# A change to a kernel

A Trainium2 kernel in raw Bass for eight cores. Each change is traced through the code before it is run; then its result is given, and at the end why.

## The inputs

From the reference program:

~~~python
D_MODEL = 1024
BATCH = 1
SEQ = 1024
DEPTH = 1
CONV_CH = D_MODEL
CONV_WIDTH = 31
HEAD_DIM = 128
HEADS_PER_GROUP = 4
ATTN_GROUPS = ((128, 1), (512, 4), (2048, 16))
N_GROUPS = len(ATTN_GROUPS)
N_ATTN_HEADS = HEADS_PER_GROUP * N_GROUPS
ATTN_WIDTH = N_ATTN_HEADS * HEAD_DIM
ATTN_OUT_WIDTH = HEADS_PER_GROUP * HEAD_DIM
BLOCK = 128
D_FF = 2816
EPS = 1e-6
IN_WIDTH = 2 * CONV_CH + 3 * ATTN_WIDTH + 2 * D_MODEL
kernel_name = "hybrid_conformer_dilated_attn_block"
_drawn_inputs = setup_inputs
def setup_inputs(seed: int = 0) -> dict:
    key = jax.random.key(seed)
    ks = jax.random.split(key, 24)
    def w(k, shape, fan_in):
        return jax.random.normal(k, shape, jnp.float32) * (fan_in ** -0.5)
    def gain(k, shape):
        return 1.0 + 0.02 * jax.random.normal(k, shape, jnp.float32)
    def small(k, shape):
        return 0.02 * jax.random.normal(k, shape, jnp.float32)
    Lr = DEPTH
    return {
        "x": jax.random.normal(ks[0], (BATCH, SEQ, D_MODEL), jnp.float32),
        "ffn1_norm": gain(ks[1], (Lr, D_MODEL)),
        "ffn1_w_gate": w(ks[2], (Lr, D_MODEL, D_FF), D_MODEL),
        "ffn1_w_up": w(ks[3], (Lr, D_MODEL, D_FF), D_MODEL),
        "ffn1_w_down": w(ks[4], (Lr, D_FF, D_MODEL), D_FF),
        "mix_norm": gain(ks[5], (Lr, D_MODEL)),
        "w_in": w(ks[6], (Lr, D_MODEL, IN_WIDTH), D_MODEL),
        "conv_dw_kernel": w(ks[7], (Lr, CONV_WIDTH, CONV_CH), CONV_WIDTH),
        "conv_dw_bias": small(ks[8], (Lr, CONV_CH)),
        "conv_ln_gain": gain(ks[9], (Lr, CONV_CH)),
        "conv_ln_bias": small(ks[10], (Lr, CONV_CH)),
        "conv_w_out": w(ks[11], (Lr, CONV_CH, D_MODEL), CONV_CH),
        "attn_w_out": w(ks[12], (Lr, ATTN_OUT_WIDTH, D_MODEL), ATTN_OUT_WIDTH),
        "w_o": w(ks[13], (Lr, D_MODEL, D_MODEL), D_MODEL),
        "ffn2_norm": gain(ks[14], (Lr, D_MODEL)),
        "ffn2_w_gate": w(ks[15], (Lr, D_MODEL, D_FF), D_MODEL),
        "ffn2_w_up": w(ks[16], (Lr, D_MODEL, D_FF), D_MODEL),
        "ffn2_w_down": w(ks[17], (Lr, D_FF, D_MODEL), D_FF),
        "final_norm": gain(ks[18], (D_MODEL,)),
    }
def setup_inputs(seed=0):
    import zlib
    import numpy as np
    out = dict(_drawn_inputs(seed))
    spreads = {}
    factors = {'ffn1_norm': 6.014,
     'mix_norm': 6.257,
     'conv_dw_bias': 34.26,
     'conv_ln_gain': 172.755,
     'conv_ln_bias': 177.68,
     'ffn2_norm': 28.902,
     'final_norm': 24.284}
    for name, (base, spread) in spreads.items():
        noise = np.random.default_rng([zlib.crc32(name.encode()), seed]).standard_normal(out[name].shape)
        drawn = base * np.exp(spread * noise) if base else spread * noise
        out[name] = __import__('jax').numpy.asarray(drawn.astype(out[name].dtype))
    for name, factor in factors.items():
        out[name] = (out[name] * factor).astype(out[name].dtype)
    return out
~~~

## The kernel

This version passes the check below. Parts that the changes do not touch are left out, as marked.

~~~python
from contextlib import ExitStack
import numpy as np
import concourse.bass as bass
from concourse import mybir
F32 = mybir.dt.float32
F32R = mybir.dt.float32r
ALU = mybir.AluOpType
ACT = mybir.ActivationFunctionType
AXX = mybir.AxisListType.X
CORES = 8
P = 128
SEQ = 1024
D_MODEL = 1024
KT = D_MODEL // P
# ... lines 15 to 18 left out
SLOTS = 4
GROUPS = 3
DILATION = (1, 4, 16)
SCALE = float(P) ** -0.5
EPS = 1e-6
MASKED = 1e30
WINDOW = 2 * P
OWN = 3 * P
TOKENS = 704
PART = TOKENS // 2
NEAR = 320
NEAR_EACH = 192
CONV_FROM = 48
# ... lines 32 to 43 stand in the diff
GRANULE = 512
RING = 10
STAGE = 7
# ... lines 47 to 49 left out
for _c, _n in enumerate(CHUNKS):
    for _i in range(_n):
        G_TILE.append(_g)
        D_TILE.append(len(LOADS))
        _w = STAGE if _c else 4
        LOADS.append((_g, _w))
# ... lines 56 to 109 left out
SLAB = 1024
# ... lines 111 to 137 left out
BANK_USES, B_TILE, B_UP, B_DOWN = [], [], [], []
# ... lines 139 to 162 left out
Q_UNIT, Q_T_UNIT, K_UNIT = (0, 1, 3), (2, 4, 5), 6
LAST_PIECES = ((0, 384), (384, 768), (768, 1024))
FROM_ACT = 384
LAST_FEATURES = 4 * (len(FF2) - 1)
def build_block(nc, first_in, x_in, w_slabs, taps_in, consts, slopes_in, dists, final_gain, out):
    with ExitStack() as ctx:
        def alloc(name, shape, dt=F32, scope=ctx):
            return scope.enter_context(nc.sbuf_tensor(name, shape, dt))
# ... lines 171 to 175 left out
        taps = alloc("taps", [P, KT * TAPS])
        const = alloc("const", [P, N_CONST])
        ident = const[:, C_IDENT:C_IDENT + P]
# ... lines 179 to 187 stand in the diff
        neg_max = alloc("neg_max", [P, SLOTS])
        denom = alloc("denom", [P, SLOTS])
        row_sq = alloc("row_sq", [P, 2, 3])
        row_rstd = alloc("row_rstd", [P, 2])
        with ExitStack() as model:
            h_hi = alloc("h_hi", [P, KT, TOKENS], F32R, model)
            h_lo = alloc("h_lo", [P, KT, TOKENS], F32R, model)
            t_hi = alloc("t_hi", [P, 3, 4, PART], F32R, model)
            t_lo = alloc("t_lo", [P, 3, 4, PART], F32R, model)
        with ExitStack() as opening:
            alloc("h_first", [P, 2 * KT * TOKENS], F32, opening)
            squares1 = alloc("squares1", [P, KT, TOKENS], F32, opening)
        with ExitStack() as attention:
            p_t = alloc("p_t", [P, KEYS], F32, attention)
            gates = alloc("gates", [P, 2, D_MODEL], F32, attention)
            a_hi = alloc("a_hi", [P, SLOTS, P], F32R, attention)
            a_lo = alloc("a_lo", [P, SLOTS, P], F32R, attention)
            n_hi = alloc("n_hi", [P, KT, P], F32R, attention)
            n_lo = alloc("n_lo", [P, KT, P], F32R, attention)
            late_raw = alloc("late_raw", [P, 2, 2 * SLAB], F32, attention)
            alloc("attention_rest", [P, 2 * KT * TOKENS - KEYS - 2 * D_MODEL - 2 * SLOTS * P - 2 * KT * P - 4 * SLAB], F32,
                  attention)
            v_tok = [alloc(f"v_tok{g}", [P, BLOCKS[g], SLOTS * P], F32, attention) for g in range(GROUPS)]
            x_own = alloc("x_own", [P, D_MODEL], F32, attention)
# ... lines 212 to 218 stand in the diff
            alloc("attention_place", [P, 2 * KT * TOKENS - 6 * SLAB], F32, second)
            f2_hi = alloc("f2_hi", [P, FT, P], F32R, second)
            f2_lo = alloc("f2_lo", [P, FT, P], F32R, second)
            alloc("x_own_place", [P, sum(BLOCKS) * SLOTS * P + D_MODEL - 2 * FT * P], F32, second)
            later_raw = alloc("later_raw", [P, 2 * SLAB], F32, second)
        alloc("h_place", [P, 2 * KT * TOKENS + 24 * PART])
        with ExitStack() as ffn1:
            x_and_norms = alloc("x_and_norms", [P, N_VEC + KT * TOKENS], F32, ffn1)
            vec = x_and_norms[:, 0:N_VEC]
            x_t = x_and_norms[:, N_VEC:].rearrange("p (k t) -> p k t", k=KT)
            first_load = x_and_norms[:, 0:N_VEC + TOKENS]
            f_hi = alloc("f_hi", [P, max(CHUNKS), TOKENS], F32R, ffn1)
# ... lines 231 to 233 left out
            acc = alloc("acc", [P, TOKENS], F32, ffn1)
            half_sum = acc[:, :].rearrange("p (h t) -> p h t", h=2)
        with ExitStack() as mixer:
            alloc("norms_place", [P, N_VEC], F32, mixer)
            with ExitStack() as convolution:
                z = alloc("z", [P, KT, 2, CONV_EACH], F32, convolution)
            with ExitStack() as squares:
                y_square = alloc("y_square", [P, KT, P], F32, squares)
            alloc("z_place", [P, KT, 2, CONV_EACH], F32, mixer)
            with ExitStack() as gating:
                u_gate = alloc("u_gate", [P, 2, 2 * CONV_EACH], F32, gating)
                u_val = alloc("u_val", [P, 2, 2 * CONV_EACH], F32, gating)
# ... lines 246 to 251 stand in the diff
            q_t = [alloc(f"q_t{g}", [P, SLOTS, P], F32, mixer) for g in range(GROUPS)]
            own_hi = alloc("own_hi", [P, KT, P], F32R, mixer)
            own_lo = alloc("own_lo", [P, KT, P], F32R, mixer)
        with ExitStack() as last:
            alloc("norms_kept", [P, N_VEC], F32, last)
            mix_a = alloc("mix_a", [P, D_MODEL], F32, last)
            x2 = mix_a
            mix = alloc("mix", [P, D_MODEL], F32, last)
# ... lines 260 to 266 stand in the diff
            h2_lo = alloc("h2_lo", [P, KT, P], F32R, last)
        ps = ctx.enter_context(nc.psum_tensor("ps", [P, 8, 512], F32))
        def pair(b):
# ... lines 270 to 272 left out
        def bank(n):
            return ps[:, (n + BANK_FROM) % 8, :]
        def parts(ap):
            return ap.rearrange("p (h t) -> p h t", h=2)
        def conv_columns(ap):
            return ap[:, NEAR:TOKENS].rearrange("p (s j) -> p s j", s=2)[:, :, CONV_FROM:NEAR_EACH]
# ... lines 279 to 282 left out
        SET_A, SET_B = (7, 0, 1), (2, 3, 4)
        SCORE_BANKS = (SET_A, SET_A, SET_B, SET_A)
        WEIGHT_BANKS = (SET_A, SET_B, SET_A, SET_B)
# ... lines 286 to 305 left out
        slab_rounded, slab_split, slab_used = sem("slab_rounded"), sem("slab_split"), sem("slab_used")
# ... lines 307 to 320 left out
        v_ready, v_made, k_ready, k_made = sem("v_ready"), sem("v_made"), sem("k_ready"), sem("k_made")
        own_made = sem("own_made")
        q_ready, q_made, q_turned, q_t_made = sem("q_ready"), sem("q_made"), sem("q_turned"), sem("q_t_made")
# ... lines 324 to 328 left out
        scores_ready, biased, max_made, max_negated = (
            sem("scores_ready"), sem("biased"), sem("max_made"), sem("max_negated"))
        exp_made, denom_inverted, p_ready = sem("exp_made"), sem("denom_inverted"), sem("p_ready")
        p_turned, p_t_made = sem("p_turned"), sem("p_t_made")
        o_ready, a_rounded, a_ready = sem("o_ready"), sem("a_rounded"), sem("a_ready")
# ... lines 334 to 344 left out
        down2_ready, most_added, x3_made, gained, out_stored = (
            sem("down2_ready"), sem("most_added"), sem("x3_made"), sem("gained"), sem("out_stored"))
# ... lines 347 to 352 stand in the diff
                return flat(raw[:, 4 * n:4 * n + 4, :])
            if n < N_RAW + 2:
# ... lines 355 to 362 left out
        def raw_slab(s):
            return raw_slot(s // 2)[:, s % 2 * SLAB:(s % 2 + 1) * SLAB]
# ... lines 365 to 393 left out
        def _(sp):
# ... lines 395 to 400 left out
            for d in range(1, N_LOADS):
# ... lines 402 to 406 left out
                if d >= 2:
                    sp.wait_ge(granule_split, sum(LOADS[d - 2]))
# ... lines 409 to 419 left out
            for d in range(N_DMAS):
                if d < N_RAW:
                    sp.wait_ge(granule_split, sum(LOADS[min(N_LOADS - 2 + d, N_LOADS - 1)]))
                else:
                    if d == EXTRA_FROM[0]:
                        sp.wait_ge(v_ready, sum(BLOCKS))
                    if d == EXTRA_FROM[1]:
                        sp.wait_ge(scores_ready, SLOTS * GROUPS)
                    if d == EXTRA_FROM[2]:
                        sp.wait_ge(o_ready, SLOTS)
# ... lines 430 to 441 left out
            sp.dma_start(out[:, FROM_ACT:D_MODEL], mix[:, FROM_ACT:D_MODEL]).then_inc(out_stored, 16)
            sp.wait_ge(out_stored, 32)
        @block.gpsimd
        def _(pool):
# ... lines 446 to 460 left out
            for i in range(KT):
                pool.wait_ge(u_gated, i + 1)
                pool.wait_ge(u_scaled, 2 * i + 2)
                p.tensor_tensor(z[:, i].rearrange("p s j -> p (s j)"), u_val[:, i % 2], u_gate[:, i % 2],
                                ALU.mult).then_inc(z_made, 1)
            pool.wait_ge(o_ready, SLOTS)
            pool.wait_ge(gates_ready, 4)
            pool.dma_start(gain_row[:, :], final_gain.to_broadcast([P, D_MODEL])).then_inc(gain_loaded, 16)
        @block.tensor
        def _(pe):
# ... lines 471 to 476 left out
            def cols(k, width=P):
                return slice(k * width, (k + 1) * width)
            def opened(s, first, before=1):
                first.then_inc(slab_used if s else granule_used, before)
            def wait_bank(b):
                if b >= 8:
                    what, n = BANK_USES[b - 8]
# ... lines 484 to 486 left out
            def both_parts(b, g, k, moving, start, stop):
                hi, lo = w_hi[:, g % RING, cols(k)], w_lo[:, g % RING, cols(k)]
                m_hi, m_lo = moving
                dst = [pair(b)[:, h] for h in range(2)]
# ... lines 491 to 537 left out
            def product(dst, g, n, start, stop):
# ... lines 539 to 541 left out
                for k in range(4):
                    hi, lo = w_hi[:, g % RING, cols(k)], w_lo[:, g % RING, cols(k)]
# ... lines 544 to 593 left out
            def value_slab(g, j, banks):
                s = S_V[g][j]
                pe.wait_ge(slab_split, s + 1)
                for kk in range(2):
                    k = 2 * j + kk
# ... lines 599 to 605 stand in the diff
                            opened(s, first)
                        if k == KT - 1:
                            end.then_inc(v_ready, 1)
# ... lines 609 to 612 left out
            statistics(1, lambda h: bank(4 + h)[:, 0:PART]).then_inc(mean_ready, 1)
            for d in range(KT):
                end = pe.transpose(bank(6 + d // 4)[:, cols(d % 4)], x_t[:, d, OWN:OWN + P], ident)
            end.then_inc(x_turned, 1)
            value_slab(2, 2, (0, 1, 2, 3))
            for i in range(KT):
                for w in range(2):
# ... lines 620 to 628 left out
                    for k in range(KT):
                        first, end = products(two(bank(b)[:, 0:2 * CONV_EACH]), weights(s, cols(k)),
                                              (conv_columns(h_hi[:, k]), conv_columns(h_lo[:, k])), k == 0, k == KT - 1)
                        if k == 0:
                            opened(s, first)
# ... lines 634 to 640 stand in the diff
                elif n < 8:
                    pe.wait_ge(v_made, n - 4 + 1)
                else:
                    wait_read(*UNITS[n - 8])
            def queries(g):
                wait_unit(Q_UNIT[g])
                for j in range(4):
                    s = S_Q[g] + j
                    pe.wait_ge(slab_split, s + 1)
                    for kk in range(2):
                        k = 2 * j + kk
                        first, end = products(bank(4 + Q_UNIT[g]), (own_hi[:, k], own_lo[:, k]),
# ... lines 653 to 656 left out
            def turn_queries(g):
                pe.wait_ge(q_made, g + 1)
                wait_unit(Q_T_UNIT[g])
# ... lines 660 to 678 left out
            for g in (2, 1, 0):
                for m in range(SLOTS):
# ... lines 681 to 683 left out
            def channel_mean(done):
                src = y if done is y_mean_ready else y_square
                for i in range(KT):
                    end = pe.matmul(bank(LN_BANK)[:, 0:P], mean_ones, src[:, i, :], start=(i == 0), stop=(i == KT - 1))
                end.then_inc(done, 1)
# ... lines 689 to 706 stand in the diff
                if m == 3:
                    pe.wait_ge(y_rooted, 1)
                if m >= 2:
                    pe.wait_ge(a_ready, m - 1)
                for n in range(KEYS // P):
                    end = pe.transpose(bank(WEIGHT_BANKS[m][n // 4])[:, cols(n % 4)], s_buf[m % 2][:, cols(n)], ident)
                    if n % 4 == 3 or n == KEYS // P - 1:
# ... lines 714 to 727 stand in the diff
                    first, end = products(bank(banks[h]), left, weights(s, cols(h, 512)), start, stop)
                    if h == 0:
                        opened(s, first)
                    if stop:
                        end.then_inc(done, 1)
            def gate_slabs(w, first, end):
                if first == 0:
                    if w:
                        pe.wait_ge(gates_kept, 2)
                    else:
                        pe.wait_ge(v_made, sum(BLOCKS))
                for k in range(first, end):
                    rows_slab(S_GATES + w * KT + k, (own_hi[:, k], own_lo[:, k]), GATE_BANKS, k == 0, k == KT - 1, gates_ready)
            pe.wait_ge(k_made, SLOTS * GROUPS - 2)
# ... lines 742 to 747 left out
            pe.wait_ge(v_made, BLOCKS[2] + 1)
# ... lines 749 to 753 left out
            attend(0)
            turn_weights(1)
            gate_slabs(0, 4, 6)
# ... lines 757 to 763 stand in the diff
            gate_slabs(1, 0, 2)
            pe.wait_ge(y_squared, 1)
            channel_mean(y_var_ready)
            attend(2)
            gate_slabs(1, 2, 3)
            turn_weights(3)
# ... lines 770 to 776 stand in the diff
            def turn_mixed(j):
                pe.wait_ge(mixed, j + 1)
                if j >= 2:
                    pe.wait_ge(m_ready, j - 1)
                for i in range(2):
                    end = pe.transpose(quarter(TURN_BANK[j])[:, cols(i)], mix[:, cols(2 * j + i)], ident)
# ... lines 783 to 885 left out
        def _(act):
# ... lines 887 to 889 left out
            a.activation(row_rstd[:, 0:1], eps[:, :], ACT.Copy).then_inc(table_loaded, 1)
# ... lines 891 to 897 left out
            def split_to(g):
                while ops_done[0] < len(F_OPS) and F_OPS[ops_done[0]][2] < g:
# ... lines 900 to 910 left out
                    a.activation(ringed(w_hi, first, n, wide), staged(d, at, n, wide), ACT.Copy).then_inc(granule_rounded, n)
                    ops_done[0] += 1
            def split_until(n):
                split_to(G_END)
                for s in range(done[0], min(n, N_SLABS)):
# ... lines 916 to 921 left out
                    a.activation(ring_slab(w_hi, s), raw_slab(s), ACT.Copy).then_inc(slab_rounded, 1)
# ... lines 923 to 947 left out
            a.activation(parts(rstd[:, :]), pair(B_TILE[0] + 4), ACT.Sqrt, bias=eps[:, :]).then_inc(rooted, 1)
            def round_form(n):
                a.activation(form_hi(n), form_temp(n), ACT.Copy).then_inc(form_rounded, 1)
            def round_hidden1(i):
                act.wait_ge(hid_made, i + 1)
                a.activation(f_hi[:, i - FIRST_TILE[chunk_of(i)]], hid, ACT.Copy).then_inc(f_rounded, 1)
# ... lines 954 to 980 left out
            for c, n in enumerate(CHUNKS):
                for i in range(max(PLAIN, FIRST_TILE[c]), FIRST_TILE[c] + n):
# ... lines 983 to 990 left out
                    a.activation(gbuf[:, first_part], part_bank(B_TILE[i] + 1), ACT.Copy).then_inc(p1_kept, 1)
# ... lines 992 to 1011 left out
            for h in range(2):
                a.activation(x_own[:, h * 512:(h + 1) * 512], bank(6 + h), ACT.Copy).then_inc(x_own_made, 1)
# ... lines 1014 to 1025 left out
            act.wait_ge(token_made, len(TOKEN_BLOCKS))
            keep_values(2, 0)
            def keep_queries(g):
# ... lines 1029 to 1032 left out
                else:
                    act.wait_ge(z_made, KT)
                a.activation(q_tok[:, g % 2], bank(4 + Q_UNIT[g]), ACT.Copy,
# ... lines 1036 to 1043 stand in the diff
            keep_queries(2)
            keep_turned_queries(1)
            at_slab(S_K[2])
            keep_turned_queries(2)
            for g in (2, 1, 0):
                for m in range(SLOTS):
# ... lines 1050 to 1054 left out
            def normalise(m):
                act.wait_ge(denom_inverted, m + 1)
# ... lines 1057 to 1070 stand in the diff
            normalise(0)
            at_slab(S_V[1][3])
            keep_values(1, 4)
# ... lines 1074 to 1099 left out
            a.activation(ln_rstd[:, :], bank(LN_BANK)[:, 0:P], ACT.Sqrt, bias=eps[:, :]).then_inc(y_rooted, 1)
# ... lines 1101 to 1110 left out
            a.activation(n_hi[:, :, :], y[:, :, :], ACT.Copy).then_inc(n_rounded, 1)
# ... lines 1112 to 1114 left out
            for j in range(4):
                at_slab(S_CONV + 2 * j + 3)
                act.wait_ge(m_turned, j + 1)
                a.activation(m_hi[:, 2 * j:2 * j + 2, :], quarter(TURN_BANK[j]).rearrange("p (i t) -> p i t", i=2),
                             ACT.Copy).then_inc(m_rounded, 1)
            def row_squares(n, i, lo, hi):
                if n or i:
                    act.wait_ge(row_squared, 2 * n + i)
                a.activation(sq_row[:, 0:hi - lo], x2[:, lo:hi], ACT.Square, accum_out=row_sq[:, n, i:i + 1]).then_inc(
# ... lines 1124 to 1146 left out
            def round_hidden(n):
                tiles = FF2[n] // P
                act.wait_ge(f2_turned, n + 1)
                a.activation(f2_hi[:, 4 * n:4 * n + tiles, :],
                             bank(TURN_BANK[n % 2])[:, 0:FF2[n]].rearrange("p (i t) -> p i t", i=tiles),
                             ACT.Copy).then_inc(f2_rounded, 1)
# ... lines 1153 to 1171 left out
            a.activation(mix[:, 0:FROM_ACT], mix[:, 0:FROM_ACT], ACT.Copy, scale=row_rstd[:, 1:2]).then_inc(final_made[0], 1)
# ... lines 1173 to 1175 left out
        def _(dve):
# ... lines 1177 to 1180 left out
            def split_to(g):
                while ops_done[0] < len(F_OPS) and F_OPS[ops_done[0]][2] < g:
                    d, at, first, n, wide = F_OPS[ops_done[0]]
                    dve.wait_ge(granule_rounded, first + n)
                    v.tensor_tensor(ringed(w_lo, first, n, wide), staged(d, at, n, wide),
                                    ringed(w_hi, first, n, wide).bitcast(F32), ALU.subtract).then_inc(granule_split, n)
                    ops_done[0] += 1
            def split_until(n):
                split_to(G_END)
                for s in range(done[0], min(n, N_SLABS)):
                    dve.wait_ge(slab_rounded, s + 1)
                    v.tensor_tensor(ring_slab(w_lo, s), raw_slab(s), ring_slab(w_hi, s).bitcast(F32),
                                    ALU.subtract).then_inc(slab_split, 1)
# ... lines 1194 to 1196 left out
            def prep(n, d, gain):
                g = vec[:, gain + d:gain + d + 1]
                if n:
                    v.tensor_scalar(h_hi[:, d], x_t[:, d], g, None, ALU.mult).then_inc(prep_rounded, 1)
                dve.wait_ge(prep_rounded, KT * n + d + 1)
                v.scalar_tensor_tensor(h_lo[:, d], x_t[:, d], g, h_hi[:, d].bitcast(F32), ALU.mult,
                                       ALU.subtract).then_inc(prep_ready, 1)
# ... lines 1204 to 1228 left out
            v.reciprocal(rstd[:, :], rstd[:, :]).then_inc(rstd_ready, 1)
            dve.wait_ge(rstd_ready, 1)
            def normalise(dst, k0, n, part):
                for k in range(n):
                    v.scalar_tensor_tensor(dst[:, k], x_t[:, k0 + k, part], vec[:, V_NORM1 + k0 + k:V_NORM1 + k0 + k + 1],
                                           rstd[:, part], ALU.mult, ALU.mult).then_inc(normed, 1)
            def rest_of_form(n):
                dve.wait_ge(form_rounded, n + 1)
                v.tensor_tensor(form_lo(n), form_temp(n), form_hi(n).bitcast(F32), ALU.subtract).then_inc(form_ready, 1)
            def second_half_forms(k0):
# ... lines 1239 to 1243 left out
                v.tensor_tensor(spare(1)[:, k], spare(1)[:, k], half_sum, ALU.subtract).then_inc(t3_made, 1)
                v.tensor_tensor(spare(0)[:, k], half_sum, spare(0)[:, k], ALU.add).then_inc(t2_made, 1)
            for i in range(PLAIN):
                split_to(G_TILE[i] + RING)
                dve.wait_ge(gate_ready, i + 1)
                v.tensor_tensor(parts(gbuf), pair(B_TILE[i]), parts(rstd[:, :]), ALU.mult).then_inc(gate_scaled, 1)
# ... lines 1250 to 1252 left out
                v.tensor_tensor(gbuf, gbuf, rstd[:, :], ALU.mult).then_inc(gate_weighted, 1)
                if i == 1:
                    dve.wait_ge(normed, 8)
                    v.tensor_tensor(spare(0), spare(0), spare(1), ALU.subtract).then_inc(t1_made, 1)
# ... lines 1257 to 1262 left out
                v.tensor_tensor(parts(hid), pair(B_UP[i]), parts(gbuf), ALU.mult).then_inc(hid_made, 1)
# ... lines 1264 to 1273 left out
                v.tensor_tensor(f_lo[:, i], hid, f_hi[:, i].bitcast(F32), ALU.subtract).then_inc(f_ready, 1)
            dve.wait_ge(normed, 16)
            v.tensor_tensor(spare(0), spare(1), spare(0), ALU.subtract).then_inc(t4_made, 1)
# ... lines 1277 to 1299 left out
            def make_hidden(i):
# ... lines 1301 to 1304 left out
                v.tensor_tensor(hid, hid, gbuf, ALU.mult).then_inc(hid_made, 1)
            def rest_of_hidden1(i, f):
                dve.wait_ge(f_rounded, i + 1)
                v.tensor_tensor(f_lo[:, f], hid, f_hi[:, f].bitcast(F32), ALU.subtract).then_inc(f_ready, 1)
            for c, n in enumerate(CHUNKS):
                for i in range(max(PLAIN, FIRST_TILE[c]), FIRST_TILE[c] + n):
# ... lines 1311 to 1319 left out
                    v.tensor_tensor(half_sum[:, 0], part_bank(b), gbuf[:, first_part], ALU.subtract).then_inc(u2_made, 1)
# ... lines 1321 to 1329 left out
                    v.tensor_tensor(hid[:, second_part], half_sum[:, 1], part_bank(b + 3), ALU.subtract).then_inc(c22_made, 1)
                    v.tensor_tensor(gbuf[:, second_part], part_bank(b + 3), half_sum[:, 0],
                                    ALU.subtract).then_inc(t5_made, 1)
# ... lines 1333 to 1342 left out
                last = FIRST_TILE[c] + n - 1
# ... lines 1344 to 1380 left out
            v.reciprocal(rstd[:, :], rstd[:, :]).then_inc(rstd_ready, 1)
# ... lines 1382 to 1389 left out
            def conv_steps(count):
                for n in range(conv_done[0], min(conv_done[0] + count, CONV_STEPS)):
# ... lines 1392 to 1405 left out
                    else:
                        v.scalar_tensor_tensor(y[:, i, :], src, k, y[:, i, :], ALU.mult, ALU.add).then_inc(conv_step, 1)
# ... lines 1408 to 1410 left out
            for i in range(KT):
                at_slab(S_U + 2 * i)
                for w, dst in enumerate((u_gate, u_val)):
# ... lines 1414 to 1418 left out
                    v.tensor_tensor(two(dst[:, i % 2]), two(bank(U_BANK[i % 2][w])[:, 0:2 * CONV_EACH]),
                                    conv_columns(rstd[:, :]), ALU.mult).then_inc(u_scaled, 1)
# ... lines 1421 to 1424 left out
            dve.wait_ge(token_made, len(TOKEN_BLOCKS))
            v.tensor_scalar(half_rstd[:, :], tok_rstd[:, OWN_BLOCK:OWN_BLOCK + 1], 0.5, None, ALU.mult).then_inc(half_made, 1)
            at_slab(S_V[2][3])
            conv_steps(10)
            def keep_keys(g, m):
                (lo, hi), n = SPAN[g], (2 - g) * SLOTS + m
                dve.wait_ge(k_ready, n + 1)
                v.tensor_tensor(k_t[g][:, m, :], bank(4 + K_UNIT + n)[:, 0:hi - lo], rstd[:, lo:hi],
                                ALU.mult).then_inc(k_made, 1)
            at_slab(S_Q[2] + 3)
            for g in (2, 1, 0):
                for m in range(SLOTS):
                    at_slab(S_K[g] + m)
                    keep_keys(g, m)
                    conv_steps(4 * BLOCKS[g] - 4)
# ... lines 1440 to 1443 left out
            def soften(m):
                for g in range(GROUPS):
                    at = slice(KEY_AT[g], KEY_AT[g + 1])
# ... lines 1447 to 1453 stand in the diff
                dve.wait_ge(max_made, m + 1)
                v.tensor_scalar(neg_max[:, m:m + 1], denom[:, m:m + 1], -SCALE, None, ALU.mult).then_inc(max_negated, 1)
            def invert_sum(m):
                dve.wait_ge(exp_made, m + 1)
# ... lines 1458 to 1465 stand in the diff
            conv_steps(9)
            at_slab(S_V[1][1])
# ... lines 1468 to 1490 left out
            v.tensor_tensor(y[:, :, :], y[:, :, :], over_tiles(bank(LN_BANK)[:, 0:P]), ALU.subtract).then_inc(y_centred, 1)
            dve.wait_ge(y_centred, 1)
            v.tensor_tensor(y_square[:, :, :], y[:, :, :], y[:, :, :], ALU.mult).then_inc(y_squared, 1)
# ... lines 1494 to 1499 left out
            v.tensor_tensor(y[:, :, :], y[:, :, :], over_tiles(ln_rstd[:, :]), ALU.mult).then_inc(y_scaled, 1)
            dve.wait_ge(y_scaled, 1)
            for i in range(KT):
                v.tensor_scalar(y[:, i, :], y[:, i, :], vec[:, V_LNG + i:V_LNG + i + 1], vec[:, V_LNB + i:V_LNB + i + 1],
                                ALU.mult, ALU.add).then_inc(y_biased, 1)
# ... lines 1505 to 1509 left out
            v.tensor_tensor(n_lo[:, :, :], y[:, :, :], n_hi[:, :, :].bitcast(F32), ALU.subtract).then_inc(n_ready, 1)
            at_slab(S_ATTN + 3)
            for h in range(2):
# ... lines 1513 to 1515 left out
                v.scalar_tensor_tensor(mix_a[:, at], gates[:, 1, at], 1.0, bank(YA_BANKS[h]), ALU.add,
                                       ALU.mult).then_inc(ya_gated, 1)
            def rest_of_mixed(j):
                dve.wait_ge(m_rounded, j + 1)
                v.tensor_tensor(m_lo[:, 2 * j:2 * j + 2, :], quarter(TURN_BANK[j]).rearrange("p (i t) -> p i t", i=2),
                                m_hi[:, 2 * j:2 * j + 2, :].bitcast(F32), ALU.subtract).then_inc(m_ready, 1)
            for j in range(4):
# ... lines 1523 to 1526 left out
                v.scalar_tensor_tensor(mix[:, at], gates[:, 0, at], 1.0, quarter(YC_BANK[j]), ALU.add,
                                       ALU.mult).then_inc(yc_gated, 1)
# ... lines 1529 to 1535 left out
            def rest_of_h2(j):
                dve.wait_ge(h2_rounded, 2 * j + 2)
                for k in (2 * j, 2 * j + 1):
                    v.scalar_tensor_tensor(h2_lo[:, k, :], quarter(TURN_BANK[j])[:, k % 2 * P:k % 2 * P + P],
                                           vec[:, V_NORM2 + k:V_NORM2 + k + 1], h2_hi[:, k, :].bitcast(F32),
                                           ALU.mult, ALU.subtract).then_inc(h2_ready, 1)
# ... lines 1542 to 1567 left out
            def weigh_hidden(n):
# ... lines 1569 to 1572 left out
                v.scalar_tensor_tensor(f2[:, n % 2, 0:FF2[n]], bank(HIDDEN_BANKS[n % 2][1])[:, 0:FF2[n]], row_rstd[:, 0:1],
                                       g2[:, n % 2, 0:FF2[n]], ALU.mult, ALU.mult).then_inc(f2_made, 1)
            def rest_of_hidden(n):
                tiles = FF2[n] // P
                dve.wait_ge(f2_rounded, n + 1)
                v.tensor_tensor(f2_lo[:, 4 * n:4 * n + tiles, :],
                                bank(TURN_BANK[n % 2])[:, 0:FF2[n]].rearrange("p (i t) -> p i t", i=tiles),
                                f2_hi[:, 4 * n:4 * n + tiles, :].bitcast(F32), ALU.subtract).then_inc(f2_ready, 1)
# ... lines 1581 to 1596 left out
            def close_piece(i):
                lo, hi = LAST_PIECES[i]
# ... lines 1599 to 1602 left out
            def gain_piece(i):
                lo, hi = LAST_PIECES[i]
                dve.wait_ge(x3_made, i + 1)
                v.tensor_tensor(mix[:, lo:hi], x2[:, lo:hi], gain_row[:, lo:hi], ALU.mult).then_inc(gained, 1)
# ... lines 1607 to 1619 left out
            v.tensor_scalar(mix[:, FROM_ACT:D_MODEL], mix[:, FROM_ACT:D_MODEL], row_rstd[:, 1:2], None,
                            ALU.mult).then_inc(final_made[1], 1)
def _shape_constants():
    consts = np.zeros((P, N_CONST), np.float32)
    consts[:, C_IDENT:C_IDENT + P] = np.eye(P)
    consts[:, C_MEAN:C_MEAN + P] = 1.0 / D_MODEL
    slope_cols = np.zeros((P, N_SLOPES), np.float32)
    heads = np.arange(1, SLOTS * GROUPS + 1, dtype=np.float32)
    slopes = np.power(np.float32(2.0), -8.0 * heads / np.float32(SLOTS * GROUPS))
    for m in range(SLOTS):
        for g in range(GROUPS):
            slope_cols[:, m * GROUPS + g] = -slopes[g * SLOTS + m] * DILATION[g] / SCALE
    return consts, slope_cols
def _column_tokens(core):
    end = WINDOW * (core // 2 + 1) + core % 2
    own = end - 2 * np.arange(4 * P, 0, -1)
# ... lines 1636 to 1650 stand in the diff
    gate, up, down = (t[n][0] for n in ("ffn1_w_gate", "ffn1_w_up", "ffn1_w_down"))
    for c, n in enumerate(CHUNKS):
        first = FIRST_TILE[c]
        for i in range(first, first + n):
            g, u = _columns(gate, i * P), _columns(up, i * P)
            half = SLAB // 2
            if i == 0:
                yield np.stack([g.reshape(P, 4, 2 * P), u.reshape(P, 4, 2 * P)], axis=2).reshape(P, 2 * SLAB)
                continue
            yield np.concatenate([g, u] if i < PLAIN else [g[:, :half], u[:, half:], g[:, half:], u[:, :half]], axis=1)
        rows = down[first * P:(first + n) * P].reshape(n, P, KT, P)
# ... lines 1662 to 1666 left out
def _slabs(t):
# ... lines 1668 to 1671 left out
    def pairs_of_rows(first):
        rows = w_in[:, first:first + 512].reshape(4, 2, P, 512)
# ... lines 1674 to 1678 left out
    def values(g):
# ... lines 1680 to 1697 left out
    rows = t["conv_w_out"][0].reshape(2, 4, P, 4, 256)
# ... lines 1699 to 1701 left out
    rows = t["w_o"][0].reshape(2, 4, P, 4, 256)
    for j, half in WO_ORDER:
        yield rows[half, :, :, j].transpose(1, 0, 2).reshape(P, SLAB)
    gate, up, down = (t[n][0] for n in ("ffn2_w_gate", "ffn2_w_up", "ffn2_w_down"))
# ... lines 1706 to 1738 left out
    for core in range(CORES):
# ... lines 1740 to 1752 left out
    for core in range(CORES):
# ... lines 1754 to 1756 left out
~~~

## The check

Each version is built for the chip and then run in the instruction-level simulator with its race detector on. The run must end, and the outputs must be finite and agree with the reference within bounds. A version can fail by a data race, a semaphore race, a deadlock, NaN or inf, wrong values, a read of memory that it has not written, or a refusal by the build. The simulator fills memory that was never written with NaN and refuses most reads of bytes that still belong to an earlier tile.

## Change 1, to the kernel above

~~~diff
--- before.py
+++ after.py
@@ -32,12 +32,20 @@
 CONV_EACH = NEAR_EACH - CONV_FROM
 SPAN = ((NEAR, TOKENS), (P, 4 * P), (0, 4 * P))
 BLOCKS = tuple((hi - lo) // P for lo, hi in SPAN)
-KEYS = sum(hi - lo for lo, hi in SPAN)
-KEY_AT = (0, 384, 768, KEYS)
-TOKEN_BLOCKS = tuple(slice(_t, _t + P) for _t in (0, P, 2 * P, 3 * P, NEAR, NEAR + P, NEAR + 2 * P))
-TOKEN_FROM = (0, 0, 0, 1, 2, 3, 4, 5, 7)
-FIRST_BLOCK = (4, 1, 0)
-OWN_BLOCK = 3
+SCORED = (3 * P, 2 * P, P)
+KEYS = sum(SCORED)
+KEY_AT = (0, 3 * P, 5 * P, KEYS)
+CLASSES = 4
+IN_CLASS = P // CLASSES
+CLASS_ORDER = (0, 2, 1, 3)
+OLDER = slice(P, OWN)
+VALUE_COLUMNS = (tuple(slice(NEAR + b * P, NEAR + (b + 1) * P) for b in range(3)),
+                 (slice(P, OWN, 2), slice(P + 1, OWN, 2), slice(OWN, OWN + P)),
+                 tuple(slice(c, 4 * P, CLASSES) for c in CLASS_ORDER))
+TOKEN_BLOCKS = VALUE_COLUMNS[2] + VALUE_COLUMNS[1] + VALUE_COLUMNS[0]
+FIRST_BLOCK = (7, 4, 0)
+OWN_BLOCK = 6
+TOKEN_FROM = (0, 0, 0, 2, 3, 4, 5, 7, 10)
 CHUNKS = (4, 4, 3, 3, 4, 4)
 PLAIN = CHUNKS[0]
 FIRST_TILE = tuple(sum(CHUNKS[:c]) for c in range(len(CHUNKS)))
@@ -179,9 +187,10 @@
         mean_ones = const[:, C_MEAN:C_MEAN + P]
         slopes = alloc("slopes", [P, N_SLOPES])
         eps = alloc("eps", [P, 1])
-        scores_odd = alloc("scores_odd", [P, KEYS])
-        rstd = scores_odd[:, 0:TOKENS]
-        gain_row = scores_odd[:, 0:D_MODEL]
+        scores_and_gain = alloc("scores_and_gain", [P, D_MODEL])
+        scores_odd = scores_and_gain[:, 0:KEYS]
+        rstd = scores_and_gain[:, 0:TOKENS]
+        gain_row = scores_and_gain[:, 0:D_MODEL]
         f2 = raw[:, 2 * STAGE - 2:2 * STAGE, :]
         tok_rstd = alloc("tok_rstd", [P, len(TOKEN_BLOCKS)])
         half_rstd = alloc("half_rstd", [P, 1])
@@ -212,7 +221,7 @@
             dist = alloc("dist", [P, KEYS], F32, attention)
             y = alloc("y", [P, KT, P], F32, attention)
         with ExitStack() as values:
-            alloc("values_place", [P, KEYS + 2 * D_MODEL + 2 * SLOTS * P + 2 * KT * P + 4 * SLAB + 768], F32, values)
+            alloc("values_place", [P, 2 * KT * TOKENS], F32, values)
             value_raw = alloc("value_raw", [P, 2, 2 * SLAB], F32, values)
         with ExitStack() as second:
             last_raw = alloc("last_raw", [P, 3, 2 * SLAB], F32, second)
@@ -246,6 +255,7 @@
             with ExitStack() as queries:
                 q_tok = alloc("q_tok", [P, 2, SLOTS * P], F32, queries)
             scores_even = alloc("scores_even", [P, KEYS], F32, mixer)
+            y_pairs = alloc("y_pairs", [P, 4, P], F32, mixer)
             s_buf = (scores_even, scores_odd)
             ln_rstd = alloc("ln_rstd", [P, P], F32, mixer)
             k_t = [alloc(f"k_t{g}", [P, SLOTS, BLOCKS[g] * P], F32, mixer) for g in range(GROUPS)]
@@ -260,7 +270,7 @@
             g2 = mix[:, :].rearrange("p (a b) -> p a b", a=2)
             m_hi = alloc("m_hi", [P, KT, P], F32R, last)
             sq_row = alloc("sq_row", [P, 512], F32, last)
-            alloc("ln_place", [P, KT * 2 * CONV_EACH + KEYS + P - 3 * D_MODEL - 512], F32, last)
+            alloc("ln_place", [P, KT * 2 * CONV_EACH + KEYS + 5 * P - 3 * D_MODEL - 512], F32, last)
             key_raw = alloc("key_raw", [P, 3, 2 * SLAB], F32, last)
             m_lo = alloc("m_lo", [P, KT, P], F32R, last)
             h2_hi = alloc("h2_hi", [P, KT, P], F32R, last)
@@ -347,6 +357,10 @@
         final_made = [sem(f"final_made{h}") for h in range(2)]
         def flat(ap):
             return ap.rearrange("p a b -> p (a b)")
+        def in_order(ap):
+            return ap.rearrange("p (t b c) -> p c b t", b=2, c=2)
+        def in_classes(ap):
+            return ap.rearrange("p (c b t) -> p c b t", b=2, c=2)
         def raw_slot(d):
             n = SLOT[d]
             if n < N_RAW:
@@ -599,7 +613,7 @@
                     if g == 2:
                         pe.wait_ge(prep_ready, KT + k + 1)
                     for b in range(BLOCKS[g]):
-                        t = slice(SPAN[g][0] + b * P, SPAN[g][0] + (b + 1) * P)
+                        t = VALUE_COLUMNS[g][b]
                         first, end = products(bank(banks[b]), (h_hi[:, k, t], h_lo[:, k, t]),
                                               weights(s, cols(kk, 512)), k == 0, k == KT - 1)
                         if kk == 0 and b == 0:
@@ -634,7 +648,7 @@
                     end.then_inc(u_ready, 1)
             value_slab(2, 3, (0, 1, 2, 3))
             def wait_read(what, count):
-                pe.wait_ge({"q": q_made, "q_t": q_t_made, "k": k_made}[what], count)
+                pe.wait_ge({"q": q_made, "q_t": q_t_made, "k": k_made}[what], 2 * count if what == "q_t" else count)
             def wait_unit(n):
                 if n < 4:
                     pe.wait_ge(u_scaled, 2 * (KT - 2) + n + 1)
@@ -689,18 +703,25 @@
             def scores(m):
                 if m == 0:
                     pe.wait_ge(k_made, SLOTS * GROUPS)
-                    pe.wait_ge(q_t_made, GROUPS)
+                    pe.wait_ge(q_t_made, 2 * GROUPS)
                 elif m == 1:
                     pe.wait_ge(biased, GROUPS)
                 elif m == 2:
                     pe.wait_ge(v_made, sum(BLOCKS))
                 else:
-                    pe.wait_ge(p_t_made, 3)
+                    pe.wait_ge(p_t_made, 2)
                     pe.wait_ge(a_ready, 1)
-                for g in range(GROUPS):
-                    end = pe.matmul(bank(SCORE_BANKS[m][g])[:, 0:BLOCKS[g] * P], q_t[g][:, m, :], k_t[g][:, m, :],
-                                    start=True, stop=True)
-                    end.then_inc(scores_ready, 1)
+                near, middle, far = (bank(b) for b in SCORE_BANKS[m])
+                pe.matmul(near[:, 0:3 * P], q_t[0][:, m, :], k_t[0][:, m, :], start=True, stop=True).then_inc(scores_ready, 1)
+                for c in range(2):
+                    rows = cols(c, 2 * IN_CLASS)
+                    pe.matmul(middle[rows, 0:P], q_t[1][:, m, rows], k_t[1][:, m, c:2 * P:2], start=True, stop=True)
+                pe.matmul(middle[:, P:2 * P], q_t[1][:, m, :], k_t[1][:, m, 2 * P:3 * P], start=True, stop=True).then_inc(
+                    scores_ready, 1)
+                for n, c in enumerate(CLASS_ORDER):
+                    rows = cols(n, IN_CLASS)
+                    end = pe.matmul(far[rows, 0:P], q_t[2][:, m, rows], k_t[2][:, m, c:4 * P:CLASSES], start=True, stop=True)
+                end.then_inc(scores_ready, 1)
             def turn_weights(m):
                 pe.wait_ge(p_ready, m + 1)
                 pe.wait_ge(biased, GROUPS * (2, 3, 4, 4)[m])
@@ -714,14 +735,17 @@
                         end.then_inc(p_turned, 1)
             def attend(m):
                 pe.wait_ge(v_made, sum(BLOCKS))
-                pe.wait_ge(p_t_made, 3 * (m + 1))
-                n = 0
-                for g in range(GROUPS):
-                    for b in range(BLOCKS[g]):
-                        end = pe.matmul(bank(WEIGHT_BANKS[m][0])[:, 0:P], v_tok[g][:, b, cols(m)], p_t[:, cols(n)],
-                                        start=(n == 0), stop=(n == KEYS // P - 1))
-                        n += 1
-                end.then_inc(o_ready, 1)
+                pe.wait_ge(p_t_made, 2 * (m + 1))
+                dst = bank(WEIGHT_BANKS[m][0])
+                for b in range(3):
+                    pe.matmul(dst[:, 0:P], v_tok[0][:, b, cols(m)], p_t[:, cols(b)], start=(b == 0), stop=False)
+                for c in range(2):
+                    rows = cols(c, 2 * IN_CLASS)
+                    pe.matmul(dst[:, rows], v_tok[1][:, c, cols(m)], p_t[:, cols(3)][:, rows], start=False, stop=False)
+                for n in range(CLASSES):
+                    rows = cols(n, IN_CLASS)
+                    pe.matmul(dst[:, rows], v_tok[2][:, n, cols(m)], p_t[:, cols(5)][:, rows], start=False, stop=False)
+                pe.matmul(dst[:, 0:P], v_tok[1][:, 2, cols(m)], p_t[:, cols(4)], start=False, stop=True).then_inc(o_ready, 1)
             def rows_slab(s, left, banks, start, stop, done):
                 pe.wait_ge(slab_split, s + 1)
                 for h in range(2):
@@ -757,7 +781,7 @@
             scores(3)
             gate_slabs(0, 6, 8)
             pe.wait_ge(conv_step, CONV_STEPS)
-            pe.wait_ge(p_t_made, 6)
+            pe.wait_ge(p_t_made, 4)
             channel_mean(y_mean_ready)
             attend(1)
             turn_weights(2)
@@ -770,7 +794,7 @@
             gate_slabs(1, 3, 5)
             attend(3)
             gate_slabs(1, 5, 8)
-            pe.wait_ge(p_t_made, 9)
+            pe.wait_ge(p_t_made, 6)
             for k in range(SLOTS):
                 pe.wait_ge(a_ready, k + 1)
                 rows_slab(S_ATTN + k, (a_hi[:, k], a_lo[:, k]), YA_BANKS, k == 0, k == SLOTS - 1, ya_ready)
@@ -1036,8 +1060,10 @@
                              scale=tok_rstd[:, OWN_BLOCK:OWN_BLOCK + 1]).then_inc(q_made, 1)
             def keep_turned_queries(g):
                 act.wait_ge(q_turned, g + 1)
-                a.activation(q_t[g][:, :, :], bank(4 + Q_T_UNIT[g]).rearrange("p (m t) -> p m t", m=SLOTS),
-                             ACT.Copy).then_inc(q_t_made, 1)
+                turned = bank(4 + Q_T_UNIT[g]).rearrange("p (m t b c) -> p m t b c", m=SLOTS, b=2, c=2)
+                sorted_q = q_t[g][:, :, :].rearrange("p m (c b t) -> p m t b c", b=2, c=2)
+                for c in range(2):
+                    a.activation(sorted_q[:, :, :, :, c], turned[:, :, :, :, c], ACT.Copy).then_inc(q_t_made, 1)
             keep_queries(0)
             keep_queries(1)
             keep_turned_queries(0)
@@ -1057,14 +1083,14 @@
                 a.activation(s_buf[m % 2][:, :], s_buf[m % 2][:, :], ACT.Copy,
                              scale=denom[:, m:m + 1]).then_inc(p_ready, 1)
             def keep_turned_weights(m):
-                for n in range(3):
+                for n in range(2):
                     width = min(512, KEYS - 512 * n)
-                    act.wait_ge(p_turned, 3 * m + n + 1)
+                    act.wait_ge(p_turned, 2 * m + n + 1)
                     a.activation(p_t[:, 512 * n:512 * n + width], bank(WEIGHT_BANKS[m][n])[:, 0:width],
                                  ACT.Copy).then_inc(p_t_made, 1)
             def round_output(m):
                 act.wait_ge(o_ready, m + 1)
-                a.activation(a_hi[:, m, :], bank(WEIGHT_BANKS[m][0])[:, 0:P], ACT.Copy).then_inc(a_rounded, 1)
+                a.activation(in_order(a_hi[:, m, :]), in_classes(bank(WEIGHT_BANKS[m][0])[:, 0:P]), ACT.Copy).then_inc(a_rounded, 1)
             at_slab(S_V[1][0])
             exponentials(0)
             at_slab(S_V[1][1])
@@ -1447,7 +1473,7 @@
                     n = m * GROUPS + g
                     dve.wait_ge(scores_ready, n + 1)
                     v.scalar_tensor_tensor(s_buf[m % 2][:, at], dist[:, at], slopes[:, n:n + 1],
-                                           bank(SCORE_BANKS[m][g])[:, 0:BLOCKS[g] * P], ALU.mult,
+                                           bank(SCORE_BANKS[m][g])[:, 0:SCORED[g]], ALU.mult,
                                            ALU.add).then_inc(biased, 1)
                 dve.wait_ge(biased, 3 * (m + 1))
                 v.tensor_reduce(denom[:, m:m + 1], s_buf[m % 2][:, :], AXX, ALU.max).then_inc(max_made, 1)
@@ -1458,8 +1484,8 @@
                 v.reciprocal(denom[:, m:m + 1], denom[:, m:m + 1]).then_inc(denom_inverted, 1)
             def rest_of_output(m):
                 dve.wait_ge(a_rounded, m + 1)
-                v.tensor_tensor(a_lo[:, m, :], bank(WEIGHT_BANKS[m][0])[:, 0:P], a_hi[:, m, :].bitcast(F32),
-                                ALU.subtract).then_inc(a_ready, 1)
+                v.tensor_tensor(in_order(a_lo[:, m, :]), in_classes(bank(WEIGHT_BANKS[m][0])[:, 0:P]),
+                                in_order(a_hi[:, m, :].bitcast(F32)), ALU.subtract).then_inc(a_ready, 1)
             at_slab(S_V[1][0])
             conv_steps(9)
             soften(0)
@@ -1636,15 +1662,18 @@
     return np.concatenate([own, own[NEAR:] - 1])
 def _distances(core):
     tokens = _column_tokens(core)
-    query = tokens[OWN:OWN + P, None]
-    cols = []
-    for g, (lo, hi) in enumerate(SPAN):
-        key = tokens[None, lo:hi]
-        back = query - key
-        steps = back // DILATION[g]
-        valid = (key >= 0) & (back >= 0) & (back % DILATION[g] == 0) & (steps <= P)
-        cols.append(np.where(valid, steps, MASKED))
-    return np.concatenate(cols, axis=1).astype(np.float32)
+    query = tokens[OWN:OWN + P].reshape(IN_CLASS, CLASSES)
+    out = np.empty((P, KEYS), np.float32)
+    for n, c in enumerate(CLASS_ORDER):
+        near, middle, far = VALUE_COLUMNS
+        columns = (near, (middle[c % 2], middle[2]), (far[n],))
+        for g, pieces in enumerate(columns):
+            key = np.concatenate([tokens[piece] for piece in pieces])[None, :]
+            back = query[:, c, None] - key
+            steps = back // DILATION[g]
+            valid = (key >= 0) & (back >= 0) & (back % DILATION[g] == 0) & (steps <= P)
+            out[n * IN_CLASS:(n + 1) * IN_CLASS, KEY_AT[g]:KEY_AT[g + 1]] = np.where(valid, steps, MASKED)
+    return out
 def _columns(w, first):
     return w[:, first:first + P].reshape(KT, P, P).transpose(1, 0, 2).reshape(P, SLAB)
 def _loads(t):
~~~

### Trace

1. The diff in order.
 - Constants: `SCORED`, `KEYS`, `KEY_AT`, the classes, `VALUE_COLUMNS`, `TOKEN_BLOCKS` and block indices.
 - `scores_and_gain` replaces the owner of `scores_odd`, `rstd` and `gain_row`.
 - `values_place`, `y_pairs` and `ln_place` sizes; `KEYS` also resizes `p_t`, `dist`, `scores_even` and `attention_rest`.
 - `in_order` and `in_classes` views.
 - Value products read strided `h_hi`/`h_lo` columns.
 - `q_t_made` counts double; `p_t_made` and `p_turned` go from three to two per head.
 - `scores` writes row slices of SET_A/SET_B; `attend` writes column slices.
 - ACT sorts the queries and unsorts `a_hi`; DVE reads `SCORED` widths and unsorts `a_lo`.
 - `_distances` is rebuilt.

2. Constants. `SCORED` = (384, 256, 128), so `KEYS` = 768 and `KEY_AT` = (0, 384, 640, 768). `BLOCKS` stays (3, 3, 4), total 10. `slice(3, 512, 4)` has 128 columns and `slice(129, 384, 2)` has 128. `TOKEN_BLOCKS` has 4 + 3 + 3 = 10 entries. Entry 6 is columns 384..511, agreeing with `OWN_BLOCK = 6`; `FIRST_BLOCK` = (7, 4, 0) agrees. `TOKEN_FROM` ends at 10. The statistics loop using them is left out.

3. Are needed keys dropped? Columns 0..511 are two tokens apart. Dilation 4 is two columns, so a query sees its own parity in columns 128..383 plus the own block. Dilation 16 is eight columns, which lies within a class modulo 4. In `scores`, rows 0:64 hold classes 0 and 2 and use `k_t[1][:, m, 0:256:2]`; rows 64:128 hold 1 and 3 and use `1:256:2`. Far trip n=1 has c=2, rows 32:64, keys `2:512:4`; n=3 has rows 96:128, keys `3:512:4`. `_distances` writes the same rows from `query[:, c]` with `middle[c % 2], middle[2]` and `far[n]`. Scores and masks line up.

4. Is row-sliced PSUM output legal, and do the starts destroy results? Outputs start at partitions 0, 32, 64 or 96, the column tile positions permitted. Each start clears written-bits over its quadrants, not data (the Trainium skill, "PSUM — Partial Sum Buffer"). The later `middle[:, P:2 * P]` start leaves columns 0:128 readable, and nothing accumulates onto them. Three `scores_ready` increments per head remain, on matmuls completing in order. Closed.

5. `attend`. Near b=0 starts all 128 columns of `dst`; subsequent slices use `start=False` and add. Middle c=0 uses `v_tok[1][:, 0]` with `p_t` block 3, columns 0:64. Far n=2 uses `v_tok[2][:, 2]` (class 1) with block 5, columns 64:96. Own keys use block 4. The value rows match the key order of the scores, and the final matmul carries `o_ready`.

6. Query and output order. A position is 4t + 2b + c; the sorted index is (c, b, t), so n=1 is b=1, c=0, or class 2, matching `CLASS_ORDER`. The ACT copies have free shape 4×32×2, three free dims. Two copies per group give 6, and `2 * GROUPS` = 6. `wait_read` doubles for `q_t`. The two DVE and ACT unsorting operands have free shape 2×2×32, and only one DVE input is PSUM. Legal and consistent.

7. Weight turning. `KEYS // P` = 6, so n=3 and n=5 increment `p_turned`: 2 per head. ACT copies 512 then 256 columns, waiting for 2m+1 and 2m+2. `attend(3)` waits 8, the total. `scores(3)` waits 2, `channel_mean` 4, and attention output 6: heads 0, 0-1 and 0-2, as their old multiples of three meant. `keep_turned_weights(m)` overwrites `p_t` only after head m's transposes, which PE completes behind `attend(m-1)`. No deadlock appears.

8. Mixer layout. `scores_even` 768 + `y_pairs` 512 = 1280, the old `scores_even`, so `k_t` stays put. `ln_place` = 2304 + 768 + 640 - 3584 = 128, as before, so `key_raw` stays put. `y_pairs` has no accessor printed. `scores_and_gain` holds 1024 words, enough for 704, 768 and 1024. Space shrinks.

9. Attention layout, in words. Old `values_place` was 1280 + 2048 + 1024 + 2048 + 4096 + 768 = 11264; the new form 2·8·704 = 11264. `v_tok` also still begins at 11264. `dist` is at 17408..18175 and `y` at 18176..19199. `later_raw` is 17408..19455 and now covers all of `y`, where it covered tiles 0..5. The last `y` readers, `n_hi` and `n_lo`, read every tile in one instruction, so an order that protected tiles 0..5 protects 6 and 7 too.

10. Front of the same region. `p_t` 0..767, `gates` 768..2815, `a_hi`/`a_lo` 2816..3839, `n_hi`/`n_lo` 3840..5887, `late_raw` 5888..9983. `last_raw` has three slots of 2048 words: 0..6143. Before the change, `late_raw` began at 6400, above 6143. Now slot 2 of `last_raw` (4096..6143) and slot 0 of `late_raw` (5888..7935) share 256 words, or 1 KiB per partition.

11. Is that overlap ordered? The old arrangement placed exactly three slots below `late_raw`, which suits the two staying live together during the FFN2 loads. The diff adds no wait on the SP queue. The Trainium skill ("DMA: Bandwidth & Descriptors") gives completion semaphores as the order between DMAs; queue position does not order their writes. If `late_raw` slot 0 still holds an unsplit slab when `last_raw` slot 2 is filled, the DMA write meets the ACT read in `slab_rounded` or the DVE read in `slab_split`. The `SLOT` list, `raw_slot` mapping and waits at lines 430 to 441 are left out, so the overlap is certain but simultaneous life is not.

12. `late_raw` against `h_lo`: it lies inside 5632..11263 both before and after, and `v_ready` 10 covers the readers of h. That placement adds no issue.

13. Weighing. The attention arithmetic, PSUM bits and semaphore counts close. The only open fault is the new 256-word overlap between two staging buffers, which would first show as an unordered DMA write against a staging read or another DMA. Unseen slot retirement could make it harmless, and the rest of the layout is carefully compensated. The forecast leans slightly to a pass; the riskiest access is the third `last_raw` slot, whose closing wait is not printed.

Verdict before the run: it passes the check (chance of passing: 57 in 100).

### Result

The version failed with a data race.

~~~text
RaceCondition: Single-core race (core 0)
WRITE(last_raw) without proper synchronization with prior op WRITE(late_raw) that updates slab_loaded3 to 48, but this WRITE only waited on slab_loaded3 >= 32. Both are SDMA packets (numbered per (queue, engine) ring, over the whole run, in the order their producers registered them): prior is packets on HWDGE queue of SP (qSPDynamicHW) engines 0,1,2,3,4,5,6,7,8,9,10,11,12,13,14,15 (#111 on engine 0); current is packets on HWDGE queue of SP (qSPDynamicHW) engines 0,1,2,3,4,5,6,7,8,9,10,11,12,13,14,15 (#116 on engine 0): same ring (engine 0), but no packet from #111 up to (not including) #116 ca [cut]
Prior Instruction I-248 :  SP DMACopy wait:S[slab_split]>=80 out=[dt.float32@late_raw_set:[[4096, 128], [1, 2048]]] in=[dt.float32@w_slabs_set+22020096:[[2048, 128], [1, 2048]]] queue=qSPDynamicHW mode=Copy oob_is_err=True cce_op=AluOpType.bypass single_packet=False ant_dge_precooked=True  update:S[slab_loaded3]+=16
Current Instruction I-257 :  SP DMACopy out=[dt.float32@last_raw_set+4096:[[6144, 128], [1, 2048]]] in=[dt.float32@w_slabs_set+23330816:[[2048, 128], [1, 2048]]] queue=qSPDynamicHW mode=Copy oob_is_err=True cce_op=AluOpType.bypass single_packet=False ant_dge_precooked=True  update:S[slab_loaded8]+=16
~~~

## Trying a fix

Steps 10 and 11 found it: I-248 writes `late_raw` at 0, raising `slab_loaded3` to 48; I-257 writes `last_raw` at 4096 having waited for 32. The smaller `KEYS` in `p_t` pulled the buffers together. Padding after `p_t` restores every later start, `gates` included.

~~~diff
--- before.py
+++ after.py
@@ -209,4 +209,5 @@
         with ExitStack() as attention:
             p_t = alloc("p_t", [P, KEYS], F32, attention)
+            alloc("p_t_place", [P, 4 * P], F32, attention)
             gates = alloc("gates", [P, 2, D_MODEL], F32, attention)
             a_hi = alloc("a_hi", [P, SLOTS, P], F32R, attention)
@@ -215,5 +216,5 @@
             n_lo = alloc("n_lo", [P, KT, P], F32R, attention)
             late_raw = alloc("late_raw", [P, 2, 2 * SLAB], F32, attention)
-            alloc("attention_rest", [P, 2 * KT * TOKENS - KEYS - 2 * D_MODEL - 2 * SLOTS * P - 2 * KT * P - 4 * SLAB], F32,
+            alloc("attention_rest", [P, 2 * KT * TOKENS - KEYS - 4 * P - 2 * D_MODEL - 2 * SLOTS * P - 2 * KT * P - 4 * SLAB], F32,
                   attention)
             v_tok = [alloc(f"v_tok{g}", [P, BLOCKS[g], SLOTS * P], F32, attention) for g in range(GROUPS)]
~~~

`p_t` and its pad take 768 + 512 = 1280 words, so `gates` starts at 1280 and `late_raw` at 6400, above 6143. `attention_rest` falls to 768, so `v_tok` still starts at 11264 and the total is unchanged. No operand of `last_raw` meets new neighbours. The remaining risk is `later_raw`, which now covers the last two tiles of `y`, or a value fault hidden by the race; both look unlikely. Chance of passing: 86 in 100.

The patched version passed the check.

The run confirms that 512 spare words behind `p_t` cure the overlap while change 1 stays whole; the patched version was not run on a chip. It gives up those 512 words, taken back from `attention_rest`, and adds no wait. The cause's "restores every later start" is too wide: the starts from `gates` to `late_raw` return, but `y` stays at 18176 instead of 18688. That placement passed, so nothing printed needs mending there.

## Why change 1 failed

Order on one ring does not order a write after an earlier write, and the Trainium skill, "DMA: Bandwidth & Descriptors", leaves that to the full completion semaphore. Before the change no such order was needed: disjoint addresses kept `last_raw` clear of `late_raw`. A chip is exposed too: the loads may land in either order, so a shared word can end with the wrong slab's weights.

The trace in hindsight. Steps 10 and 11 found the place and the right 256 words. Step 13 then left it as "Unseen slot retirement could make it harmless" and forecast a pass. That assumed an order which no printed line gave. The printed code pointed the other way: the old start of 6400 kept all three slots of `last_raw` clear of `late_raw`, and the diff took 512 words away there while adding no SP wait.

Several places were compensated: `values_place` was rewritten to stay at 11264, `y_pairs` fills the mixer gap, and `ln_place` still comes to 128. The space behind `p_t` was not, and neither was the space behind `dist`, where `y` moved down 512 words. So step 13's "the rest of the layout is carefully compensated" was too broad, although the move of `y` did no harm. Step 13 also calls the 256-word overlap "The only open fault", but step 10 had not compared slot 1 of `last_raw` (2048..4095) with `n_hi`. Change 1 moved `n_hi` from 4352 to 3840, so those two newly shared words 3840..4095. The printed code does not show whether waits order that pair, the run did not report it, and the patch takes the overlap away.

Step 9 lets `later_raw` grow from tiles 0 to 5 of `y` to all eight by saying that the last readers take every tile in one instruction. The printed `n_hi` and `n_lo` lines bear that out, and the patched version keeps that placement and passes, so the run shows no second fault there.

To carry over. When a constant that sizes buffers in overlaid scopes shrinks, recompute each later start against every buffer of the other scopes. A new overlap between two DMA destinations needs the second load to be ordered, directly or through a chain of waits, after the first load's completion and after any reads that still need its data. Where nothing gives that order it is a race, and where the deciding waits are not printed it stays open and must not be taken as safe.
